# A change to a kernel

A Trainium2 kernel in raw Bass. Each change is traced through the code before it is run; then its result is given, and at the end why.

## The inputs

From the reference program:

~~~python
D_MODEL = 1024
BATCH = 1
SEQ = 2048
DEPTH = 1
CTX_LEN = 256
GRID_W = 64
MIX_WIDTH = D_MODEL
CONV_WIDTH = MIX_WIDTH // 2
RG_WIDTH = MIX_WIDTH - CONV_WIDTH
CONV_K = 31
CONV_PAD = (CONV_K - 1) // 2
RG_CONV_K = 4
RG_PAD_L = RG_CONV_K // 2
RG_PAD_R = RG_CONV_K - 1 - RG_PAD_L
RG_HEADS = 8
RG_HEAD_DIM = RG_WIDTH // RG_HEADS
RG_C = 8.0
FFN_DIM = ((11 * D_MODEL // 4 + 127) // 128) * 128
FFN_CONV_K = 3
N_MOD = 6
LN_EPS = 1e-5
DEEPNORM_ALPHA = (2.0 * DEPTH) ** 0.25
DEEPNORM_BETA = (8.0 * DEPTH) ** -0.25
COL_CONV_GATE = CONV_WIDTH
COL_RG_X = 2 * CONV_WIDTH
COL_RG_GATE = 2 * CONV_WIDTH + RG_WIDTH
IN_COLS = 2 * CONV_WIDTH + 2 * RG_WIDTH
kernel_name = "hybrid_conformer_rglru_dit_trunk"
_drawn_inputs = setup_inputs
def setup_inputs(seed: int = 0) -> dict:
    key = jax.random.key(seed)
    ks = jax.random.split(key, 28)
    f32 = jnp.float32
    L, D, F = DEPTH, D_MODEL, FFN_DIM
    def nrm(k, shape, scale):
        return jax.random.normal(k, shape, f32) * scale
    a8 = jax.random.uniform(ks[17], (L, 2, RG_WIDTH), f32, 0.9, 0.999)
    s = a8 ** (1.0 / RG_C)
    rg_lambda = jnp.log(s) - jnp.log1p(-s)
    return {
        "x": nrm(ks[0], (BATCH, SEQ, D), 1.0),
        "c": nrm(ks[1], (BATCH, D), 1.0),
        "ctx": nrm(ks[2], (BATCH, CTX_LEN, D), 1.0),
        "c_ctx": nrm(ks[3], (D,), 1.0),
        "w_ada": nrm(ks[4], (L, D, N_MOD * D), 0.5 * D ** -0.5),
        "b_ada": nrm(ks[5], (L, N_MOD * D), 0.02),
        "w_in": nrm(ks[6], (L, D, IN_COLS), D ** -0.5),
        "conv_w": nrm(ks[7], (L, CONV_K, CONV_WIDTH), CONV_K ** -0.5),
        "conv_b": nrm(ks[8], (L, CONV_WIDTH), 0.02),
        "conv_ln_g": 1.0 + nrm(ks[9], (L, CONV_WIDTH), 0.02),
        "conv_ln_b": nrm(ks[10], (L, CONV_WIDTH), 0.02),
        "rg_conv_w": nrm(ks[11], (L, RG_CONV_K, RG_WIDTH), RG_CONV_K ** -0.5),
        "rg_conv_b": nrm(ks[12], (L, RG_WIDTH), 0.02),
        "rg_wa": nrm(ks[13], (L, 2, RG_HEADS, RG_HEAD_DIM, RG_HEAD_DIM), RG_HEAD_DIM ** -0.5),
        "rg_ba": nrm(ks[14], (L, 2, RG_WIDTH), 0.02),
        "rg_wx": nrm(ks[15], (L, 2, RG_HEADS, RG_HEAD_DIM, RG_HEAD_DIM), RG_HEAD_DIM ** -0.5),
        "rg_bx": nrm(ks[16], (L, 2, RG_WIDTH), 0.02),
        "rg_lambda": rg_lambda,
        "w_out": nrm(ks[18], (L, MIX_WIDTH, D), DEEPNORM_BETA * MIX_WIDTH ** -0.5),
        "ln1_g": 1.0 + nrm(ks[19], (L, D), 0.02),
        "ln1_b": nrm(ks[20], (L, D), 0.02),
        "ffn_up": nrm(ks[21], (L, D, 2 * F), D ** -0.5),
        "ffn_dw": nrm(ks[22], (L, FFN_CONV_K, FFN_CONV_K, 2 * F), 1.0 / FFN_CONV_K),
        "ffn_dw_b": nrm(ks[23], (L, 2 * F), 0.02),
        "ffn_down": nrm(ks[24], (L, F, D), DEEPNORM_BETA * F ** -0.5),
        "ln2_g": 1.0 + nrm(ks[25], (L, D), 0.02),
        "ln2_b": nrm(ks[26], (L, D), 0.02),
    }
def setup_inputs(seed=0):
    import zlib
    import numpy as np
    out = dict(_drawn_inputs(seed))
    spreads = {}
    factors = {'ctx': 7.147,
     'conv_b': 8.0,
     'conv_ln_g': 43.922,
     'conv_ln_b': 38.064,
     'rg_conv_b': 8.514,
     'rg_ba': 64.0,
     'rg_bx': 44.101,
     'ln1_g': 7.598,
     'ln1_b': 7.908,
     'ffn_dw_b': 23.384,
     'ln2_g': 22.794,
     'ln2_b': 22.195,
     'c_ctx': 4.469}
    for name, (base, spread) in spreads.items():
        noise = np.random.default_rng([zlib.crc32(name.encode()), seed]).standard_normal(out[name].shape)
        drawn = base * np.exp(spread * noise) if base else spread * noise
        out[name] = jnp.asarray(drawn.astype(out[name].dtype))
    for name, factor in factors.items():
        out[name] = (out[name] * factor).astype(out[name].dtype)
    return out
~~~

## The kernel

This version passes the check below. Parts that the changes do not touch are left out, as marked.

~~~python
from contextlib import ExitStack
import concourse.bass as bass
from concourse import mybir
P = 128
D = 1024
T = 2048
TC = 256
GRID_W = 64
ROWS = T // GRID_W
KT = D // P
CH = 512
NC = T // CH
CW = 512
GT = CW // P
F = 2816
NP = F // P
# ... lines 17 to 28 left out
ACT = mybir.ActivationFunctionType
ADA_G = 6
PJ_CONV, PJ_CONVB, PJ_RG, PJ_RGB, PJ_GB, PJ_TH, PJ_EX = 0, 31, 32, 36, 37, 41, 43
PJ_N = 45
TAP_N = 20
# ... lines 34 to 40 stand in the diff
W_HCTX = 0
W_RXP = W_HCTX + KT * TC
RXP = RG_L + TC + RG_R + RG_L + T + RG_R
W_SLOT = W_RXP + RXP
NSLOT = 3
W_XR = W_SLOT + NSLOT * D
W_TR = W_XR + TC + T
W_TI = W_TR + TC + T
W_S = W_TI + TC + T
W_G = W_S + TC + T
W_UP = W_G + T
UP = PAD + T + PAD
W_GW = W_UP + UP
W_LAND = W_GW + 4 * P
W_N = W_LAND + 2 * D
# ... lines 56 to 59 left out
F_YUB = F_YUA + T
F_ACTA = F_YUB + T
F_YG = F_ACTA + T
F_ACT16 = F_YG + T
F_UP16 = F_ACT16 + 2 * T
F_DOWN16 = F_UP16 + 2 * D
NI = NP // 2
NG = NC * KT
DB = 3
SCALE_TOP = (200 << 23)
# ... lines 70 to 77 stand in the diff
        def sem(name):
            return cx.enter_context(nc.semaphore(name))
        stream = sb("stream", [P, KT, T])
# ... lines 81 to 87 stand in the diff
        mean_of_model = sb("mean_of_model", [P, P])
        pj_now = sb("pj_now", [P, PJ_N])
        sp = sb("sp", [P, 5, GT, 2])
        g1s = sb("g1s", [P, KT])
        g2s = sb("g2s", [P, KT])
        h2_scale = sb("h2_scale", [P, KT])
        h2_bias = sb("h2_bias", [P, KT])
        eps_now = sb("eps_now", [P, 2])
        g2_now = sb("g2_now", [P, KT])
        tap_now = sb("tap_now", [P, 2, TAP_N])
        w_sumsq = sb("w_sumsq", [P, 2])
        act_sumsq = sb("act_sumsq", [P, 2])
        h2_sumsq = sb("h2_sumsq", [P, 2])
        bound_junk = sb("bound_junk", [P, 2, KT])
        half_bits = sb("half_bits", [P, 1], I32)
        up_scale = sb("up_scale", [P, 1], I32)
        down_scale = sb("down_scale", [P, 1], I32)
        act_scale = sb("act_scale", [P, 1], I32)
        h2_pow = sb("h2_pow", [P, 1], I32)
        up_inv = sb("up_inv", [P, 2], I32)
        down_inv = sb("down_inv", [P, 1], I32)
        act_inv = sb("act_inv", [P, 1], I32)
        h2_inv = sb("h2_inv", [P, 1], I32)
        ps = cx.enter_context(nc.psum_tensor("ps", [P, 8, CH], F32))
        def par_of(name):
            at, n = COLS[name]
# ... lines 114 to 120 stand in the diff
        streamc = stream[:].rearrange("p k (n f) -> p k n f", f=CH)
        sidec = side[:].rearrange("p k (n f) -> p k n f", f=CH)
# ... lines 123 to 128 stand in the diff
        rxp = area(W_RXP, RXP)
        LAT0 = RG_L + TC + RG_R
        rx_ctx = rxp[:, RG_L:RG_L + TC]
        rx_lat = rxp[:, LAT0 + RG_L:LAT0 + RG_L + T]
        xr = area(W_XR, TC + T)
        tr, ti, sq = area(W_TR, TC + T), area(W_TI, TC + T), area(W_S, TC + T)
        gelu_rg = area(W_G, T)
        upad = area(W_UP, UP)
        wo_at = [W_HCTX, W_HCTX + D, W_RXP, W_RXP + D, W_SLOT, W_SLOT + D, W_SLOT + 2 * D, W_XR]
        wo = [area(a, D) for a in wo_at]
        lsq = area(W_TR, KT * CH).rearrange("p (k f) -> p k f", f=CH)
        lsum, lsqs, lr0, lr = (area(W_TR + (KT + i) * CH, CH) for i in range(4))
        csq = area(W_UP, GT * CH).rearrange("p (k f) -> p k f", f=CH)
        cr0, cr = area(W_XR + D, CH), area(W_XR + D + CH, CH)
        h2_f32 = [area(W_TR + (KT + 4) * CH, CH), area(W_GW, CH)]
        ln1_scratch = (lsq, lsum, lsqs, lr0, lr)
        side16 = side[:].bitcast(F16).rearrange("p k (n two f) -> p k n two f", two=2, f=CH)
        def pair16(at, n):
            return area(at, 2 * n).bitcast(F16).rearrange("p (q two f) -> p q two f", two=2, f=n)
        zu = area(F_ZU, ZR * ZC).rearrange("p (r c) -> p r c", c=ZC)
        zg = area(F_ZG, ZR * ZC).rearrange("p (r c) -> p r c", c=ZC)
        yu = [area(F_YUA, T), area(F_YUB, T)]
        yg = area(F_YG, T)
        act = [area(F_ACTA, T), yu[1]]
        act16, up16, down16 = pair16(F_ACT16, T), pair16(F_UP16, D), pair16(F_DOWN16, D)
        land = [area(W_LAND, D), area(W_LAND + D, D)]
        lsq2 = area(F_ZU, KT * CH).rearrange("p (k f) -> p k f", f=CH)
        ln2_scratch = (lsq2,) + tuple(area(F_YUA + i * CH, CH) for i in range(4))
        par_loaded = sem("par_loaded")
        ctx_loaded = sem("ctx_loaded")
        gatew_loaded = sem("gatew_loaded")
        stored = sem("stored")
        consts = sem("consts")
# ... lines 162 to 169 stand in the diff
        h_odd = sem("h_odd")
        hctx_ready = sem("hctx_ready")
        jp_ready = sem("jp_ready")
        cg_mm = sem("cg_mm")
# ... lines 174 to 181 left out
        gate_evac = sem("gate_evac")
# ... lines 183 to 221 left out
        land_u_loaded = sem("land_u_loaded")
        land_g_loaded = sem("land_g_loaded")
# ... lines 224 to 241 left out
        h2_lo = sem("h2_lo")
        out_ready = sem("out_ready")
        ada_loaded = [sem(f"ada_loaded{i}") for i in range(4)]
        x_loaded = [sem(f"x_loaded{i}") for i in range(NC)]
# ... lines 246 to 256 stand in the diff
        before = {}
        for q in range(NSLOT):
            for i, u in enumerate(loads[q]):
                before[u] = (loads[q][i - 1], i > 0)
        nth = {u: loads[SLOT[u]].index(u) + 1 for u in USES}
        N_IN = {"cv": 0, "cg": GT, "rx": 2 * GT, "rg": 3 * GT}
# ... lines 263 to 268 stand in the diff
                   .then_inc(ada_loaded[i], 16)
            def load_slot(u, j, first):
                prev, same = before[u]
                if same:
                    sp_.wait_ge(*used(prev, j))
                elif not first:
                    sp_.wait_ge(*used(prev, j - 1))
                if u[:3] == "ada":
                    src = w_ada[2 * KT + j * KT + int(u[3:])]
                else:
                    src = w_in[N_IN[u] + j]
                sp_.dma_start(slot[SLOT[u]], src).then_inc(slot_loaded[SLOT[u]], 16)
            load_slot("cg", 0, True)
            load_slot("cv", 0, True)
            for n in range(NC):
                sp_.dma_start(streamc[:, :, n, :], xT[:, :, n * CH:(n + 1) * CH].rearrange("k p t -> p k t"))\
                   .then_inc(x_loaded[n], 16)
            sp_.dma_start(h_ctx, ctxT).then_inc(ctx_loaded, 16)
            def mixer_loads(j, first):
                if not first:
                    load_slot("cg", j, first)
                    load_slot("cv", j, first)
                load_slot("rx", j, first)
# ... lines 292 to 303 stand in the diff
                mixer_loads(j, False)
            sp_.wait_ge(rx_mm, 5 * GT)
            for m in (0, 1):
                sp_.dma_start(wo[m], w_out[m]).then_inc(wo_loaded[m], 16)
            sp_.wait_ge(rg_tap, 8 * GT)
            for m in (2, 3):
                sp_.dma_start(wo[m], w_out[m]).then_inc(wo_loaded[m], 16)
            sp_.wait_ge(rg_mm, NC * GT)
            for m in (4, 5, 6):
                sp_.dma_start(wo[m], w_out[m]).then_inc(wo_loaded[m], 16)
            for n in range(NC):
                sp_.dma_start(streamc[:, :, n, :], xT[:, :, n * CH:(n + 1) * CH].rearrange("k p t -> p k t"))\
# ... lines 316 to 321 stand in the diff
                    sp_.dma_start(land[q], src).then_inc(done, 16)
            def ffn_loads(i, last):
                land_pair(w_up[2 * i + 1], w_up[NP + 2 * i + 1], 3 * i + 1)
                land_pair(w_down[2 * i], w_down[2 * i + 1], 3 * i + 2)
                if not last:
                    land_pair(w_up[2 * i + 2], w_up[NP + 2 * i + 2], 3 * i + 3)
                    sp_.wait_ge(conv_g, 8 * (2 * i + 1))
                    sp_.dma_start(tap_now[:, 0, :], ffn_taps[2 * i + 2]).then_inc(tap_a_loaded, 16)
                    sp_.wait_ge(conv_g, 8 * (2 * i + 2))
                    sp_.dma_start(tap_now[:, 1, :], ffn_taps[2 * i + 3]).then_inc(tap_b_loaded, 16)
            ffn_loads(0, False)
            with sp_.Fori(1, NI - 1) as i:
                ffn_loads(i, False)
            ffn_loads(NI - 1, True)
            for n in range(NC):
                sp_.wait_ge(out_ready, KT * (n + 1))
                sp_.dma_start(outT[:, :, n * CH:(n + 1) * CH].rearrange("k p t -> p k t"), streamc[:, :, n, :])\
                   .then_inc(stored, 16)
# ... lines 340 to 353 stand in the diff
                    if evac is not None:
                        pe.wait_ge(evac, evac_at + n)
                    if u == "cg" and first:
                        pe.wait_ge(h_even, KT // 2 * (n + 1))
                        pe.wait_ge(h_odd, KT // 2 * (n + 1))
                    for k in range(KT):
                        mm = pe.matmul(ps[:, n, :], slot[SLOT[u]][:, k * P:(k + 1) * P], streamc[:, k, n, :],
                                       start=(k == 0), stop=(k == KT - 1))
                    mm.then_inc(done, 1)
            def gates(j, d, first):
                for i in range(10):
# ... lines 365 to 372 stand in the diff
            def mixer(j, first):
                tile("cg", j, first, None if first else rg_evac, 4 * j - 3, cg_mm)
                tile("cv", j, first, cg_evac, 4 * j + 1, cv_mm)
                pe.wait_ge(slot_loaded[2], 16 * (len(loads[2]) * j + nth["rx"]))
                if first:
                    pe.wait_ge(hctx_ready, KT)
                else:
                    pe.wait_ge(gate_evac, 20 * j - 3)
                for k in range(KT):
                    mm = pe.matmul(ps[:, 4, 0:TC], slot[2][:, k * P:(k + 1) * P], h_ctx[:, k, :],
# ... lines 383 to 399 stand in the diff
                    pe.wait_ge(rx_evac, 5)
                gates(j, 0, first)
                tile("rg", j, first, rx_evac, 5 * j + 2, rg_mm)
                gates(j, 1, first)
            mixer(0, True)
            with pe.Fori(1, GT) as j:
                mixer(j, False)
            def sum_pair(sumsq, col, squared, at, done):
                pe.wait_ge(squared, at)
                pe.matmul(ps[:, 7, col:col + 1], mean_of_model[:], sumsq[:, 0:1], start=True, stop=False)
                pe.matmul(ps[:, 7, col:col + 1], mean_of_model[:], sumsq[:, 1:2], start=False, stop=True)\
                  .then_inc(done, 1)
            def conv_stats(n, which):
                src = sidec[:, 0:GT, n, :] if which == 0 else csq
                for c in range(GT):
                    mm = pe.matmul(ps[:, 4 + which, :], mean_of_group[:], src[:, c, :],
                                   start=(c == 0), stop=(c == GT - 1))
                mm.then_inc((cmean_mm, cvar_mm)[which], 1)
            def chunk(n, conv, out, norm, first=False):
                for m in range(KT):
                    if out:
                        if first:
                            pe.wait_ge(wo_loaded[m], 16)
# ... lines 423 to 428 left out
                        for k in range(KT):
                            kk = (k + GT) % KT
                            mm = pe.matmul(ps[:, m % 4, :], wo[m][:, kk * P:(kk + 1) * P], sidec[:, kk, n, :],
                                           start=(k == 0), stop=(k == KT - 1))
                        mm.then_inc(out_mm, 1)
# ... lines 434 to 437 left out
                    if m == 1 and norm:
                        pe.wait_ge(psum_step, (KT - 1) * (n))
                        pe.matmul(ps[:, 6, :], mean_of_model[:], lsum, start=True, stop=True).then_inc(mean_mm, 1)
# ... lines 441 to 445 left out
                    if m == 4 and norm:
                        pe.wait_ge(qsum_step, (KT - 1) * (n))
                        pe.matmul(ps[:, 7, :], mean_of_model[:], lsqs, start=True, stop=True).then_inc(var_mm, 1)
            pe.wait_ge(consts, 2)
            pe.wait_ge(gate_evac, 20 * GT)
# ... lines 451 to 457 left out
            with pe.Fori(1, NC - 1) as n:
                chunk(n, True, True, True)
            chunk(NC - 1, False, True, True)
            def products(out, w16, x16, start, stop):
                for q, (a, b) in enumerate(((0, 0), (0, 1), (1, 0))):
                    mm = pe.matmul(out, w16[:, a], x16[:, b], start=start and q == 0, stop=stop and q == 2)
                return mm
            def up(i, q, n, first):
# ... lines 466 to 473 left out
                for k in range(KT):
                    mm = products(ps[:, n, :], up16[:, q % 2, :, k * P:(k + 1) * P], side16[:, k, n],
                                  k == 0, k == KT - 1)
                mm.then_inc(up_mm, 1)
            def down(i, g):
# ... lines 479 to 483 left out
                for q in range(2):
                    mm = products(ps[:, 4 + g % DB, :],
                                  down16[:, q, :, m * P:(m + 1) * P], act16[:, q, :, n * CH:(n + 1) * CH],
                                  q == 0, q == 1)
                mm.then_inc(down_mm, 1)
            def ffn(i, first, last):
                for n in range(NC):
                    up(i, 0, n, first)
                    if first and n == 0:
                        pe.wait_ge(psum_step, (KT - 1) * NC)
                        pe.matmul(ps[:, 6, :], mean_of_model[:], lsum, start=True, stop=True).then_inc(mean_mm, 1)
                    if first and n == 1:
                        pe.wait_ge(qsum_step, (KT - 1) * NC)
                        pe.matmul(ps[:, 7, :], mean_of_model[:], lsqs, start=True, stop=True).then_inc(var_mm, 1)
# ... lines 498 to 519 left out
            with pe.Fori(1, NI - 1) as i:
# ... lines 521 to 523 left out
            for n in range(NC + 1):
# ... lines 525 to 530 left out
                    pe.wait_ge(lnewton, 4 * (NC + n - 1))
                if n > 0:
                    pe.wait_ge(psum_step, (KT - 1) * (NC + n))
                    pe.matmul(ps[:, 0, :], mean_of_model[:], ln2_scratch[1], start=True, stop=True).then_inc(mean_mm, 1)
                    pe.wait_ge(qsum_step, (KT - 1) * (NC + n))
# ... lines 536 to 548 stand in the diff
            def unit(j, d):
                q = 2 * j + d
                a.wait_ge(gate_evac, 20 * j + 10 * d + 5)
                a.activation(sq, tr, ACT.Tanh, scale=pj_now[:, PJ_TH + d:PJ_TH + d + 1],
                             bias=pj_now[:, PJ_TH + d:PJ_TH + d + 1]).then_inc(rg_act, 1)
# ... lines 554 to 557 left out
            def gates(j, d, first):
                if not (first and d == 0):
                    a.wait_ge(unit_done, 2 * j + d)
                for i in range(10):
                    a.wait_ge(gate_mm, 20 * j + 10 * d + i + 1)
                    at, n = (0, TC) if i % 5 == 0 else (TC + (i % 5 - 1) * CH, CH)
                    dst = (tr, ti)[i // 5]
# ... lines 565 to 570 stand in the diff
                        a.wait_ge(rg_tap, 8 * j)
                    a.wait_ge(cg_mm, 4 * j + n + 1)
                    a.activation(rx_lat[:, n * CH:(n + 1) * CH], ps[:, n, :], ACT.Sigmoid).then_inc(cg_evac, 1)
# ... lines 574 to 591 stand in the diff
            def chunk(n, conv, norm, later=True):
                if conv:
                    if n != -1:
                        a.wait_ge(cvar_mm, n + 1)
# ... lines 596 to 604 left out
                if conv:
                    a.wait_ge(cvar_mm, n + 2)
                    a.activation(cr0, ps[:, 5, :], ACT.Ln, bias=eps_now[:, 0:1]).then_inc(clog, 1)
                    a.wait_ge(clog, n + 2)
                    a.activation(cr0, cr0, ACT.Exp, scale=-0.5).then_inc(cexp, 1)
                    for c in range(GT):
                        a.wait_ge(cnorm, GT * (n + 1) + c + 1)
                        a.activation(sidec[:, c, n + 1, :], sidec[:, c, n + 1, :], ACT.Silu, scale=cln_g[:, c:c + 1],
# ... lines 613 to 629 left out
            def rstd_guess(n, bank, lr0):
                a.wait_ge(var_mm, n)
                a.activation(lr0, ps[:, bank, :], ACT.Ln, bias=eps_now[:, 1:2]).then_inc(llog, 1)
                a.wait_ge(llog, n)
                a.activation(lr0, lr0, ACT.Exp, scale=-0.5).then_inc(lexp, 1)
            def square_pair(p, junk):
                for q, loaded in enumerate((land_u_loaded, land_g_loaded)):
                    a.wait_ge(loaded, 16 * (p + 1))
                    a.activation(junk[:, 0, q].bitcast(BF16), land[q], ACT.Square,
                                 accum_out=w_sumsq[:, q:q + 1]).then_inc(w_square, 1)
            def high_part(x16, q, scale, ready, at):
                a.wait_ge(ready, at)
                a.activation(x16[:, q, 0], land[q], ACT.Copy, scale=scale[:].bitcast(F32))
                a.activation(land[q], land[q], ACT.Copy, scale=scale[:].bitcast(F32)).then_inc(w_hi, 1)
            chunk(-1, True, False)
            a.wait_ge(prep_step, AFFINE_STEP)
            a.activation(bound_junk[:, 0], h2_scale[:], ACT.Square, scale=float(D) ** 0.5,
                         accum_out=h2_sumsq[:, 0:1]).then_inc(bound_sq, 1)
            a.activation(bound_junk[:, 1], h2_bias[:], ACT.Square, accum_out=h2_sumsq[:, 1:2]).then_inc(bound_sq, 1)
# ... lines 649 to 653 left out
            with a.Fori(2, NC - 1) as n:
# ... lines 655 to 675 left out
            def square_act(i, t):
                a.wait_ge((act_a_done, act_b_done)[t], i + 1)
                a.activation(act16[:, t, 0].bitcast(BF16), act[t], ACT.Square,
                             accum_out=act_sumsq[:, t:t + 1]).then_inc(act_square, 1)
            def high_acts(i):
                a.wait_ge(act_scale_step, 5 * i + 3)
                for t in range(2):
                    a.activation(act16[:, t, 0], act[t], ACT.Copy, scale=act_scale[:].bitcast(F32)).then_inc(act_hi, 1)
# ... lines 684 to 747 left out
            with a.Fori(1, NI - 1) as i:
# ... lines 749 to 764 left out
        def _(v):
            v.wait_ge(par_loaded, 16)
# ... lines 767 to 775 left out
            def link(i):
                nonlocal c
                c += 1
                i.then_inc(prep_step, 1)
                v.wait_ge(prep_step, c)
            v.wait_ge(prep, 2)
            e, r, r2, acc, neg = (sp[:, i] for i in (1, 0, 2, 3, 4))
            link(v.tensor_scalar(r2, e, 2.0, None, ALU.add))
            link(v.reciprocal(acc, r2))
            link(v.tensor_tensor(r, e, acc, ALU.mult))
            link(v.tensor_tensor(r2, r, r, ALU.mult))
            link(v.tensor_scalar(acc, r2, 1.0 / 17, 1.0 / 15, ALU.mult, ALU.add))
            for odd in (13, 11, 9, 7, 5, 3, 1):
                link(v.tensor_tensor(acc, acc, r2, ALU.mult))
                link(v.tensor_scalar(acc, acc, 1.0 / odd, None, ALU.add))
            link(v.tensor_tensor(acc, acc, r, ALU.mult))
            link(v.tensor_scalar(neg, neg, 0.0, 0.5, ALU.max, ALU.mult))
# ... lines 793 to 809 stand in the diff
                                ALU.mult, ALU.add).then_inc(hctx_ready, 1)
            def conv_taps(j, lo, hi):
                for k in range(lo, hi):
                    if k == 0:
                        v.wait_ge(jp_ready, j + 1)
                        v.wait_ge(cv_evac, NC * (j + 1))
                        i = v.tensor_scalar(side[:, j, :], upad[:, 0:T], pj_now[:, 0:1],
                                            pj_now[:, PJ_CONVB:PJ_CONVB + 1], ALU.mult, ALU.add)
                    else:
                        v.wait_ge(conv_tap, CONV_K * j + k)
                        i = v.scalar_tensor_tensor(out=side[:, j, :], in0=upad[:, k:k + T], scalar=pj_now[:, k:k + 1],
                                                   in1=side[:, j, :], op0=ALU.mult, op1=ALU.add)
                    i.then_inc(conv_tap, 1)
            def rg_conv(j):
                for k in range(RG_K):
                    w, b = pj_now[:, PJ_RG + k:PJ_RG + k + 1], pj_now[:, PJ_RGB:PJ_RGB + 1]
                    for half, (dst, src) in enumerate(((xr[:, TC:TC + T], rxp[:, LAT0 + k:LAT0 + k + T]),
                                                       (xr[:, 0:TC], rxp[:, k:k + TC]))):
                        if k == 0:
                            i = v.tensor_scalar(dst, src, w, b, ALU.mult, ALU.add)
                        else:
                            v.wait_ge(rg_tap, 8 * j + 2 * (k - 1) + half + 1)
                            i = v.scalar_tensor_tensor(out=dst, in0=src, scalar=w, in1=dst, op0=ALU.mult, op1=ALU.add)
                        i.then_inc(rg_tap, 1)
            def unit(j, d):
                q = 2 * j + d
                v.wait_ge(gate_evac, 20 * j + 10 * d + 10)
                v.scalar_tensor_tensor(out=ti, in0=ti, scalar=1.0, in1=xr, op0=ALU.add, op1=ALU.mult)\
                 .then_inc(unit_step, 1)
                v.wait_ge(rg_act, 3 * (q + 1))
                v.scalar_tensor_tensor(out=sq, in0=tr, scalar=1.0, in1=sq, op0=ALU.add, op1=ALU.mult)\
# ... lines 841 to 845 left out
                if d == 0:
                    v.tensor_tensor_scan(out=ti[:, 0:TC], data0=tr[:, 0:TC], data1=sq[:, 0:TC], initial=0.0,
                                         op0=ALU.mult, op1=ALU.add).then_inc(unit_step, 1)
                    v.wait_ge(unit_step, 4 * q + 4)
                    v.tensor_tensor_scan(out=side[:, GT + j, :], data0=tr[:, TC:], data1=sq[:, TC:],
                                         initial=ti[:, TC - 1:TC], op0=ALU.mult, op1=ALU.add).then_inc(unit_done, 1)
                else:
                    v.tensor_tensor_scan(out=ti[:, 0:TC][:, back], data0=tr[:, 0:TC][:, back],
                                         data1=sq[:, 0:TC][:, back], initial=0.0,
                                         op0=ALU.mult, op1=ALU.add).then_inc(unit_step, 1)
                    v.wait_ge(unit_step, 4 * q + 4)
                    v.tensor_tensor_scan(out=ti[:, TC:][:, back], data0=tr[:, TC:][:, back],
                                         data1=sq[:, TC:][:, back], initial=ti[:, 0:1],
                                         op0=ALU.mult, op1=ALU.add).then_inc(scan_step, 1)
                    v.wait_ge(scan_step, j + 1)
                    v.wait_ge(unit_done, 2 * j + 1)
                    v.tensor_tensor(side[:, GT + j, :], side[:, GT + j, :], ti[:, TC:], ALU.add)\
# ... lines 863 to 867 left out
            def mixer(j, first):
# ... lines 869 to 871 left out
                for n in range(NC):
                    v.wait_ge(cg_evac, NC * j + n + 1)
                    v.wait_ge(cv_mm, NC * j + n + 1)
                    v.tensor_tensor(upad[:, PAD + n * CH:PAD + (n + 1) * CH], ps[:, n, :],
                                    rx_lat[:, n * CH:(n + 1) * CH], ALU.mult).then_inc(cv_evac, 1)
# ... lines 877 to 888 stand in the diff
                mixer(j, False)
            v.wait_ge(mod_done, GT + 1)
            link(v.tensor_scalar(g1s[:], mods[:, 0, :], 1.0 / ALPHA, None, ALU.mult))
            link(v.tensor_scalar(g2s[:], mods[:, 3, :], 1.0 / ALPHA, None, ALU.mult))
            link(v.tensor_scalar(mods[:, 2, :], mods[:, 2, :], 1.0, None, ALU.add))
            link(v.tensor_tensor(h2_scale[:], ln_g[1], mods[:, 2, :], ALU.mult))
            link(v.tensor_tensor(h2_bias[:], ln_b[1], mods[:, 2, :], ALU.mult))
            link(v.tensor_tensor(h2_bias[:], h2_bias[:], mods[:, 1, :], ALU.add))
            assert c == AFFINE_STEP, c
            def scale_of(col, top, scale, inv, done, at):
                v.tensor_scalar(half_bits[:], ps[:, 7, col:col + 1].bitcast(I32), 1, None, ALU.logical_shift_right)\
                 .then_inc(done, 1)
                v.wait_ge(done, at + 1)
                v.tensor_scalar(scale[:], half_bits[:], -1.0, float(top), ALU.mult, ALU.add).then_inc(done, 1)
# ... lines 903 to 905 left out
                v.tensor_scalar(inv, scale[:], -1.0, float(INVERSE), ALU.mult, ALU.add).then_inc(done, 1)
# ... lines 907 to 913 left out
            def newton(var, eps, r0, r, done, base, nth_guess, guess):
                v.wait_ge(guess, nth_guess)
                v.scalar_tensor_tensor(out=r, in0=var, scalar=eps, in1=r0, op0=ALU.add, op1=ALU.mult).then_inc(done, 1)
# ... lines 917 to 919 left out
                v.tensor_scalar(r, r, -0.5, 1.5, ALU.mult, ALU.add).then_inc(done, 1)
# ... lines 921 to 923 left out
            def ln_sub(q, n, bank):
                v.wait_ge(mean_mm, q + 1)
                for m in range(KT):
                    v.tensor_tensor(streamc[:, m, n, :], streamc[:, m, n, :], ps[:, bank, :], ALU.subtract)\
                     .then_inc(lsub, 1)
            def ln_mul(q, n, bank, lr0=lr0, lr=lr):
                newton(ps[:, bank, :], eps_now[:, 1:2], lr0, lr, lnewton, 4 * q, q + 1, lexp)
                for m in range(KT):
                    v.tensor_tensor(streamc[:, m, n, :], streamc[:, m, n, :], lr, ALU.mult).then_inc(lnorm, 1)
            def chunk(n, conv, out, norm, first=False):
                for m in range(KT):
                    if out:
# ... lines 936 to 939 left out
                        v.scalar_tensor_tensor(out=streamc[:, m, n, :], in0=ps[:, m % 4, :], scalar=g1s[:, m:m + 1],
                                               in1=streamc[:, m, n, :], op0=ALU.mult, op1=ALU.add)\
                         .then_inc(out_evac, 1)
                    if m == 0 and conv:
                        v.wait_ge(cmean_mm, n + 2)
                        for c_ in range(GT):
                            v.tensor_tensor(sidec[:, c_, n + 1, :], sidec[:, c_, n + 1, :], ps[:, 4, :], ALU.subtract)\
# ... lines 947 to 949 left out
                    if m == 3 and conv:
                        newton(ps[:, 5, :], eps_now[:, 0:1], cr0, cr, cnewton, 4 * (n + 1), n + 2, cexp)
# ... lines 952 to 967 left out
            def tap3(i, q, k):
# ... lines 969 to 977 left out
                v.scalar_tensor_tensor(out=y3, in0=z[:, dr:dr + ROWS, dc:dc + GRID_W],
                                       scalar=tap_now[:, q // 2, c_:c_ + 1],
                                       in1=y3, op0=ALU.mult, op1=ALU.add).then_inc(done, 1)
# ... lines 981 to 993 left out
            def add_down(i, g):
# ... lines 995 to 999 left out
                v.scalar_tensor_tensor(out=streamc[:, m, n, :], in0=ps[:, 4 + g % DB, :], scalar=g2_now[:, m:m + 1],
                                       in1=streamc[:, m, n, :], op0=ALU.mult, op1=ALU.add)\
# ... lines 1002 to 1033 left out
            with v.Fori(1, NI - 1) as i:
# ... lines 1035 to 1051 left out
        def _(g):
            g.memset(mean_of_group[:], 1.0 / CW).then_inc(consts, 1)
            g.memset(mean_of_model[:], 1.0 / D).then_inc(consts, 1)
            g.memset(upad[:, 0:PAD], 0.0).then_inc(pads, 1)
            g.memset(upad[:, PAD + T:], 0.0).then_inc(pads, 1)
# ... lines 1057 to 1062 stand in the diff
                    g.wait_ge(mean_mm, q)
                for m in range(1, KT):
                    g.wait_ge(src_ready, base + KT * n + m + 1)
                    if m > 1:
                        g.wait_ge(psum_step, (KT - 1) * q + m - 1)
                    a = streamc[:, 0, n, :] if m == 1 else lsum
                    i = g.tensor_tensor(lsum, a, streamc[:, m, n, :], ALU.add)
# ... lines 1070 to 1072 left out
                for m in range(1, KT):
# ... lines 1074 to 1077 left out
                    i = g.tensor_tensor(lsqs, a, lsq[:, m, :], ALU.add)
# ... lines 1079 to 1084 left out
            def low_part(x16, q, nth_):
                g.wait_ge(w_hi, nth_ + 1)
                g.tensor_tensor(x16[:, q, 1], land[q], x16[:, q, 0], ALU.subtract).then_inc(w_lo, 1)
# ... lines 1088 to 1091 left out
            with g.Fori(1, NC) as n:
# ... lines 1093 to 1110 left out
            with g.Fori(1, NI - 1) as i:
# ... lines 1112 to 1116 left out
def _tiles(w, rows, cols):
    return w.reshape(rows, P, cols, P).transpose(2, 1, 0, 3).reshape(cols, P, rows * P)
def _col(v):
    return v.reshape(-1, P).T
def kernel(x, c, ctx, c_ctx, w_ada, b_ada, w_in, conv_w, conv_b, conv_ln_g, conv_ln_b, rg_conv_w, rg_conv_b,
           rg_wa, rg_ba, rg_wx, rg_bx, rg_lambda, w_out, ln1_g, ln1_b, ffn_up, ffn_dw, ffn_dw_b, ffn_down,
           ln2_g, ln2_b):
    import concourse.bacc as bacc
    import numpy as np
    from concourse.bass_utils import run_bass_kernel_spmd
    A = np.asarray
    x, c, ctx, c_ctx = A(x), A(c), A(ctx), A(c_ctx)
    par = np.zeros((P, NPAR), x.dtype)
    def put(name, a):
        at, n = COLS[name]
        par[:, at:at + n] = np.ascontiguousarray(a).reshape(P, n)
    put("b_ada", _col(A(b_ada)[0]))
    pj = np.zeros((P, GT, PJ_N), x.dtype)
    pj[:, :, PJ_CONV:PJ_CONVB] = A(conv_w)[0].reshape(CONV_K, GT, P).transpose(2, 1, 0)
    pj[:, :, PJ_CONVB] = _col(A(conv_b)[0])
    pj[:, :, PJ_RG:PJ_RGB] = A(rg_conv_w)[0].reshape(RG_K, GT, P).transpose(2, 1, 0)
    pj[:, :, PJ_RGB] = _col(A(rg_conv_b)[0])
    for d in range(2):
        pj[:, :, PJ_GB + 2 * d] = _col(A(rg_ba)[0, d])
        pj[:, :, PJ_GB + 2 * d + 1] = _col(A(rg_bx)[0, d])
        pj[:, :, PJ_TH + d] = _col(A(rg_lambda)[0, d])
    put("pj", pj)
    for name, a in (("cln_g", conv_ln_g), ("cln_b", conv_ln_b), ("ln1_g", ln1_g), ("ln1_b", ln1_b),
                    ("ln2_g", ln2_g), ("ln2_b", ln2_b)):
        put(name, _col(A(a)[0]))
# ... lines 1147 to 1153 stand in the diff
            w2 = w[0, d].reshape(GT, 2, 64, 64)
            for h in range(2):
                gate[:, 64 * h:64 * h + 64, 2 * d + g, 64 * h:64 * h + 64] = w2[:, h]
    arrays = {
# ... lines 1158 to 1170 stand in the diff
    for name, a in arrays.items():
        feeds[name] = np.ascontiguousarray(a)
        args.append(nc.dram_tensor(name, a.shape, F32, kind="ExternalInput").ap())
    args.append(nc.dram_tensor("outT", (KT, P, T), F32, kind="ExternalOutput").ap())
    hybrid_layer(nc, *args)
    r = run_bass_kernel_spmd(nc, [feeds], core_ids=[0])
    out = np.asarray(r.results[0]["outT"]).reshape(D, T).T
    return np.ascontiguousarray(out).reshape(1, T, D)
~~~

## The check

Each version is built for the chip and then run in the instruction-level simulator with its race detector on. The run must end, and the outputs must be finite and agree with the reference within bounds. A version can fail by a data race, a semaphore race, a deadlock, NaN or inf, wrong values, a read of memory that it has not written, or a refusal by the build. The simulator fills memory that was never written with NaN and refuses most reads of bytes that still belong to an earlier tile.

## Change 1, to the kernel above

~~~diff
--- before.py
+++ after.py
@@ -34,7 +34,7 @@
 COLS = {}
 _at = 0
 for _name, _n in (("b_ada", ADA_G * KT), ("pj", GT * PJ_N), ("cln_g", GT), ("cln_b", GT), ("ln1_g", KT),
-                  ("ln1_b", KT), ("ln2_g", KT), ("ln2_b", KT), ("c", KT * 2)):
+                  ("ln1_b", KT), ("ln2_g", KT), ("ln2_b", KT)):
     COLS[_name] = (_at, _n)
     _at += _n
 NPAR = _at
@@ -70,8 +70,8 @@
 SCALE_TOP_DOUBLE = (199 << 23)
 EXPONENT = 0x7F800000
 INVERSE = (254 << 23)
-def hybrid_layer(nc, xT, ctxT, par, w_ada, w_in, w_gate, w_out, w_up, w_down, ffn_taps, outT):
-    AFFINE_STEP = 36
+def hybrid_layer(nc, xT, ctxT, par, w_ada, w_in, w_gate, w_out, w_up, w_down, ffn_taps, c_rows, outT):
+    AFFINE_STEP = 37
     with ExitStack() as cx:
         def sb(name, shape, dtype=F32):
             return cx.enter_context(nc.sbuf_tensor(name, shape, dtype))
@@ -81,7 +81,8 @@
         side = sb("side", [P, KT, T])
         work = sb("work", [P, W_N])
         pars = sb("pars", [P, NPAR])
-        silu_c = sb("silu_c", [P, KT, 2])
+        mod_raw = sb("mod_raw", [P, 2 * KT, 2])
+        ada_sum = sb("ada_sum", [P, KT])
         mod0 = sb("mod0", [P, 2, KT, 2])
         mods = sb("mods", [P, 4, KT])
         mean_of_group = sb("mean_of_group", [P, P])
@@ -114,7 +115,6 @@
             return pars[:, at:at + n]
         b_ada = par_of("b_ada").rearrange("p (g k) -> p g k", k=KT)
         pj = par_of("pj").rearrange("p (j c) -> p j c", c=PJ_N)
-        cvec = par_of("c").rearrange("p (k c) -> p k c", c=2)
         cln_g, cln_b = par_of("cln_g"), par_of("cln_b")
         ln_g = {1: par_of("ln1_g"), 2: par_of("ln2_g")}
         ln_b = {1: par_of("ln1_b"), 2: par_of("ln2_b")}
@@ -123,6 +123,9 @@
         ada_w = side[:].rearrange("p k (t c) -> p (k t) c", c=D)
         def area(at, n):
             return work[:, at:at + n]
+        silu_rows = area(W_LAND, 2 * D).rearrange("p (c k) -> p c k", k=D)
+        ada_junk = [area(W_TR + i * D, D) for i in range(4)]
+        ada_prod = [area(W_TI + TC + T + i * D, D) for i in range(2)]
         h_ctx = area(W_HCTX, KT * TC).rearrange("p (k t) -> p k t", t=TC)
         slot = [area(W_SLOT + s * D, D) for s in range(NSLOT)]
         gate_w = area(W_GW, 4 * P).rearrange("p (g m) -> p g m", m=P)
@@ -162,8 +165,14 @@
         pads = sem("pads")
         prep_step = sem("prep_step")
         scan_step = sem("scan_step")
+        rows_loaded = sem("rows_loaded")
         silu_done = sem("silu_done")
-        ada_mm = sem("ada_mm")
+        ada_c = sem("ada_c")
+        ada_ctx_prod = sem("ada_ctx_prod")
+        ada_ctx_sum = sem("ada_ctx_sum")
+        ada_prod_done = sem("ada_prod_done")
+        ada_sum_done = sem("ada_sum_done")
+        ctx_mod_done = sem("ctx_mod_done")
         mod_done = sem("mod_done")
         prep = sem("prep")
         h_even = sem("h_even")
@@ -246,11 +255,11 @@
         xr_loaded = [sem(f"x_again{i}") for i in range(NC)]
         slot_loaded = [sem(f"slot_loaded{i}") for i in range(NSLOT)]
         wo_loaded = [sem(f"wo_loaded{i}") for i in range(KT)]
-        USES = ["cg", "cv", "rx"] + [f"ada{t}" for t in range(KT)] + ["rg"]
-        SLOT = {"cg": 0, "cv": 1, "rx": 2, "rg": 2} | {f"ada{t}": t % 3 for t in range(KT)}
+        USES = ["cg", "cv", "rx", "rg"] + [f"ada{t}" for t in range(KT)]
+        SLOT = {"cg": 0, "cv": 1, "rx": 2, "rg": 0} | {f"ada{t}": 1 + t % 2 for t in range(KT)}
         def used(u, j):
             if u[:3] == "ada":
-                return ada_mm, 1 + KT * j + int(u[3:]) + 1
+                return ada_sum_done, KT * j + int(u[3:]) + 1
             mm, n = {"cg": (cg_mm, NC), "cv": (cv_mm, NC), "rx": (rx_mm, NC + 1), "rg": (rg_mm, NC)}[u]
             return mm, n * (j + 1)
         loads = [[u for u in USES if SLOT[u] == q] for q in range(NSLOT)]
@@ -263,6 +272,7 @@
         block = cx.enter_context(nc.Block())
         @block.sync
         def _(sp_):
+            sp_.dma_start(silu_rows, c_rows).then_inc(rows_loaded, 16)
             sp_.dma_start(pars[:], par).then_inc(par_loaded, 16)
             for i in range(4):
                 sp_.dma_start(ada_w[:, 4 * i:4 * i + 4, :], w_ada[4 * i:4 * i + 4].rearrange("t p c -> p t c"))\
@@ -292,12 +302,10 @@
                 if not first:
                     sp_.wait_ge(gate_mm, 20 * j)
                 sp_.dma_start(gate_w, w_gate[j]).then_inc(gatew_loaded, 16)
+                load_slot("rg", j, first)
                 for t in range(KT):
                     load_slot(f"ada{t}", j, first)
-                load_slot("rg", j, first)
             mixer_loads(0, True)
-            sp_.dma_start(land[0], w_up[0]).then_inc(land_u_loaded, 16)
-            sp_.dma_start(land[1], w_up[NP]).then_inc(land_g_loaded, 16)
             sp_.dma_start(tap_now[:, 0, :], ffn_taps[0]).then_inc(tap_a_loaded, 16)
             sp_.dma_start(tap_now[:, 1, :], ffn_taps[1]).then_inc(tap_b_loaded, 16)
             with sp_.Fori(1, GT) as j:
@@ -316,6 +324,9 @@
                    .then_inc(xr_loaded[n], 16)
             sp_.wait_ge(unit_done, 2 * GT)
             sp_.dma_start(wo[7], w_out[7]).then_inc(wo_loaded[7], 16)
+            sp_.wait_ge(ada_sum_done, KT * GT)
+            sp_.dma_start(land[0], w_up[0]).then_inc(land_u_loaded, 16)
+            sp_.dma_start(land[1], w_up[NP]).then_inc(land_g_loaded, 16)
             def land_pair(src_u, src_g, p):
                 for q, (src, done) in enumerate(((src_u, land_u_loaded), (src_g, land_g_loaded))):
                     sp_.wait_ge(w_lo, 2 * (p - 1) + q + 1)
@@ -340,14 +351,6 @@
             sp_.wait_ge(stored, 16 * NC)
         @block.tensor
         def _(pe):
-            pe.wait_ge(silu_done, 1)
-            for t in range(2 * KT):
-                if t % 4 == 0:
-                    pe.wait_ge(ada_loaded[t // 4], 16)
-                for k in range(KT):
-                    mm = pe.matmul(ps[:, 7, 2 * t:2 * t + 2], ada_w[:, t, k * P:(k + 1) * P], silu_c[:, k, :],
-                                   start=(k == 0), stop=(k == KT - 1))
-            mm.then_inc(ada_mm, 1)
             def tile(u, j, first, evac, evac_at, done):
                 pe.wait_ge(slot_loaded[SLOT[u]], 16 * (len(loads[SLOT[u]]) * j + nth[u]))
                 for n in range(NC):
@@ -365,8 +368,6 @@
                     q = 10 * d + i
                     if not (first and q < 4):
                         pe.wait_ge(gate_evac, 20 * j + q - 3)
-                    if q == 3:
-                        pe.wait_ge(mod_done, j + 2)
                     at, n = (0, TC) if i % 5 == 0 else (TC + (i % 5 - 1) * CH, CH)
                     pe.matmul(ps[:, 4 + q % 4, 0:n], gate_w[:, 2 * d + i // 5, :], xr[:, at:at + n],
                               start=True, stop=True).then_inc(gate_mm, 1)
@@ -383,17 +384,6 @@
                                    start=(k == 0), stop=(k == KT - 1))
                 mm.then_inc(rx_mm, 1)
                 tile("rx", j, first, cv_evac, 4 * j + 1, rx_mm)
-                if not first:
-                    pe.wait_ge(gate_evac, 20 * j)
-                else:
-                    pe.wait_ge(mod_done, 1)
-                for t in range(KT):
-                    u = f"ada{t}"
-                    pe.wait_ge(slot_loaded[SLOT[u]], 16 * (len(loads[SLOT[u]]) * j + nth[u]))
-                    for k in range(KT):
-                        mm = pe.matmul(ps[:, 7, t:t + 1], slot[SLOT[u]][:, k * P:(k + 1) * P], silu_c[:, k, 0:1],
-                                       start=(k == 0), stop=(k == KT - 1))
-                    mm.then_inc(ada_mm, 1)
                 pe.wait_ge(gatew_loaded, 16 * (j + 1))
                 pe.wait_ge(rg_tap, 8 * (j + 1))
                 if first:
@@ -536,13 +526,21 @@
                     pe.matmul(ps[:, 1, :], mean_of_model[:], ln2_scratch[2], start=True, stop=True).then_inc(var_mm, 1)
         @block.scalar
         def _(a):
-            a.wait_ge(par_loaded, 16)
-            a.activation(silu_c[:], cvec, ACT.Silu).then_inc(silu_done, 1)
+            a.wait_ge(rows_loaded, 16)
+            a.activation(silu_rows, silu_rows, ACT.Silu).then_inc(silu_done, 1)
             a.wait_ge(prep, 1)
             a.activation(sp[:, 1], sp[:, 0], ACT.Exp, scale=-1.0).then_inc(prep, 1)
+            def ctx_sum(t):
+                a.wait_ge(ada_ctx_prod, t + 1)
+                a.activation(ada_prod[t % 2], ada_prod[t % 2], ACT.Copy, accum_out=mod_raw[:, t, 1:2])\
+                 .then_inc(ada_ctx_sum, 1)
+            for t in range(KT + 2):
+                ctx_sum(t)
             a.wait_ge(mod_done, 1)
             for n in range(NC):
                 a.wait_ge(x_loaded[n], 16)
+                for t in range(KT + 2 + 2 * n, min(KT + 4 + 2 * n, 2 * KT)):
+                    ctx_sum(t)
                 for k in range(0, KT, 2):
                     a.activation(streamc[:, k, n, :], streamc[:, k, n, :], ACT.Identity, scale=mod0[:, 1, k, 0:1],
                                  bias=mod0[:, 0, k, 0:1]).then_inc(h_even, 1)
@@ -565,6 +563,11 @@
                     g = PJ_GB + 2 * d + i // 5
                     a.activation(dst[:, at:at + n], ps[:, 4 + (10 * d + i) % 4, 0:n], ACT.Tanh, scale=0.5,
                                  bias=pj_now[:, g:g + 1]).then_inc(gate_evac, 1)
+            def ada_sums(j, lo, hi):
+                for t in range(lo, hi):
+                    s_ = slot[SLOT[f"ada{t}"]]
+                    a.wait_ge(ada_prod_done, KT * j + t + 1)
+                    a.activation(s_, s_, ACT.Copy, accum_out=ada_sum[:, t:t + 1]).then_inc(ada_sum_done, 1)
             def mixer(j, first):
                 for n in range(NC):
                     if not first and n == 0:
@@ -574,18 +577,25 @@
                 a.wait_ge(rx_mm, 5 * j + 1)
                 a.activation(rx_ctx, ps[:, 4, 0:TC], ACT.Copy).then_inc(rx_evac, 1)
                 for n in range(NC):
+                    if n == 2:
+                        if not first:
+                            a.wait_ge(mod_done, j + 1)
+                        ada_sums(j, 0, 1)
                     a.wait_ge(cv_evac, 4 * j + n + 1)
                     a.wait_ge(rx_mm, 5 * j + n + 2)
                     a.activation(rx_lat[:, n * CH:(n + 1) * CH], ps[:, n, :], ACT.Copy).then_inc(rx_evac, 1)
                 a.wait_ge(jp_ready, j + 1)
                 gates(j, 0, first)
                 unit(j, 0)
+                ada_sums(j, 1, 3)
                 for n in range(NC):
                     a.wait_ge(rg_mm, 4 * j + n + 1)
                     a.activation(gelu_rg[:, n * CH:(n + 1) * CH], ps[:, n, :], ACT.Gelu_apprx_tanh)\
                      .then_inc(rg_evac, 1)
+                    ada_sums(j, 3 + n, 4 + n)
                 gates(j, 1, first)
                 unit(j, 1)
+                ada_sums(j, 7, 8)
             mixer(0, True)
             with a.Fori(1, GT) as j:
                 mixer(j, False)
@@ -793,17 +803,27 @@
             link(v.tensor_tensor(acc, acc, neg, ALU.add))
             link(v.tensor_scalar(pj[:, :, PJ_EX:PJ_EX + 2], acc, -8.0, None, ALU.mult))
             link(v.tensor_scalar(pj[:, :, PJ_TH:PJ_TH + 2], acc, 4.0, None, ALU.mult))
-            v.wait_ge(ada_mm, 1)
-            for cc in range(2):
-                link(v.tensor_tensor(mod0[:, :, :, cc], ps[:, 7, 0:4 * KT].rearrange("p (g k c) -> p g k c", k=KT, c=2)[:, :, :, cc],
-                                     b_ada[:, 0:2, :], ALU.add))
-            v.tensor_scalar(mod0[:, 1], mod0[:, 1], 1.0, None, ALU.add).then_inc(mod_done, 1)
+            raw = mod_raw[:].rearrange("p (g k) c -> p g k c", k=KT)
+            v.wait_ge(silu_done, 1)
+            for t in range(2 * KT):
+                if t % 4 == 0:
+                    v.wait_ge(ada_loaded[t // 4], 16)
+                if t > 3:
+                    v.wait_ge(ada_c, t - 3)
+                v.scalar_tensor_tensor(out=ada_junk[t % 4], in0=ada_w[:, t, :], scalar=1.0, in1=silu_rows[:, 0, :],
+                                       op0=ALU.mult, op1=ALU.mult, accum_out=mod_raw[:, t, 0:1]).then_inc(ada_c, 1)
+            v.wait_ge(ada_c, 2 * KT)
+            link(v.tensor_tensor(mod0[:, :, :, 0], raw[:, :, :, 0], b_ada[:, 0:2, :], ALU.add))
+            v.tensor_scalar(mod0[:, 1, :, 0], mod0[:, 1, :, 0], 1.0, None, ALU.add).then_inc(mod_done, 1)
             v.wait_ge(mod_done, 1)
             for n in range(NC):
                 v.wait_ge(x_loaded[n], 16)
                 for k in range(1, KT, 2):
                     v.tensor_scalar(streamc[:, k, n, :], streamc[:, k, n, :], mod0[:, 1, k, 0:1],
                                     mod0[:, 0, k, 0:1], ALU.mult, ALU.add).then_inc(h_odd, 1)
+            v.wait_ge(ada_ctx_sum, 2 * KT)
+            link(v.tensor_tensor(mod0[:, :, :, 1], raw[:, :, :, 1], b_ada[:, 0:2, :], ALU.add))
+            link(v.tensor_scalar(mod0[:, 1, :, 1], mod0[:, 1, :, 1], 1.0, None, ALU.add))
             v.wait_ge(ctx_loaded, 16)
             for k in range(KT):
                 v.tensor_scalar(h_ctx[:, k, :], h_ctx[:, k, :], mod0[:, 1, k, 1:2], mod0[:, 0, k, 1:2],
@@ -877,12 +897,12 @@
                 conv_taps(j, 0, 13)
                 v.wait_ge(rx_evac, 5 * (j + 1))
                 rg_conv(j)
-                v.wait_ge(ada_mm, 1 + KT * (j + 1))
-                v.tensor_tensor(mods[:, j, :], ps[:, 7, 0:KT], b_ada[:, 2 + j, :], ALU.add).then_inc(mod_done, 1)
                 conv_taps(j, 13, 20)
                 unit(j, 0)
                 conv_taps(j, 20, CONV_K)
                 unit(j, 1)
+                v.wait_ge(ada_sum_done, KT * (j + 1))
+                v.tensor_tensor(mods[:, j, :], ada_sum[:], b_ada[:, 2 + j, :], ALU.add).then_inc(mod_done, 1)
             v.wait_ge(pads, 5)
             mixer(0, True)
             with v.Fori(1, GT) as j:
@@ -1057,6 +1077,21 @@
             g.memset(rxp[:, 0:RG_L], 0.0).then_inc(pads, 1)
             g.memset(rxp[:, RG_L + TC:LAT0 + RG_L], 0.0).then_inc(pads, 1)
             g.memset(rxp[:, LAT0 + RG_L + T:], 0.0).then_inc(pads, 1)
+            g.wait_ge(silu_done, 1)
+            for t in range(2 * KT):
+                if t % 4 == 0:
+                    g.wait_ge(ada_loaded[t // 4], 16)
+                if t > 1:
+                    g.wait_ge(ada_ctx_sum, t - 1)
+                g.tensor_tensor(ada_prod[t % 2], ada_w[:, t, :], silu_rows[:, 1, :], ALU.mult).then_inc(ada_ctx_prod, 1)
+            def ada_products(j):
+                for t in range(KT):
+                    u = f"ada{t}"
+                    g.wait_ge(slot_loaded[SLOT[u]], 16 * (len(loads[SLOT[u]]) * j + nth[u]))
+                    g.tensor_tensor(slot[SLOT[u]], slot[SLOT[u]], silu_rows[:, 0, :], ALU.mult).then_inc(ada_prod_done, 1)
+            ada_products(0)
+            with g.Fori(1, GT) as j:
+                ada_products(j)
             def sums(q, n, src_ready, base, first=False, scratch=ln1_scratch):
                 lsq, lsum, lsqs = scratch[:3]
                 if not first:
@@ -1147,7 +1182,6 @@
     taps = np.zeros((P, NP, 2, 10), x.dtype)
     taps[:, :, :, 0:9] = A(ffn_dw)[0].reshape(9, 2, NP, P).transpose(3, 2, 1, 0)
     taps[:, :, :, 9] = A(ffn_dw_b)[0].reshape(2, NP, P).transpose(2, 1, 0)
-    put("c", np.stack([_col(c[0]), _col(c_ctx)], axis=-1))
     gate = np.zeros((GT, P, 4, P), x.dtype)
     for d in range(2):
         for g, w in enumerate((A(rg_wa), A(rg_wx))):
@@ -1158,13 +1192,14 @@
         "xT": x[0].T.reshape(KT, P, T),
         "ctxT": ctx[0].T.reshape(KT, P, TC).transpose(1, 0, 2),
         "par": par,
-        "w_ada": _tiles(A(w_ada)[0], KT, ADA_G * KT),
+        "w_ada": A(w_ada)[0].T.reshape(ADA_G * KT, P, D),
         "w_in": _tiles(A(w_in)[0], KT, 4 * GT),
         "w_gate": gate,
         "w_out": _tiles(A(w_out)[0], KT, KT),
         "w_up": _tiles(A(ffn_up)[0], KT, 2 * NP),
         "w_down": A(ffn_down)[0].reshape(NP, P, D),
         "ffn_taps": taps.transpose(1, 0, 2, 3).reshape(NP, P, TAP_N),
+        "c_rows": np.broadcast_to(np.stack([c[0], c_ctx]), (P, 2, D)),
     }
     nc = bacc.Bacc("TRN2", target_bir_lowering=False, num_devices=1, dynamic_dma_scratch_size=64)
     feeds, args = {}, []
~~~

### Trace

1. The hunks, in order.
- `COLS` loses `"c"`, so `NPAR` drops by 16 columns.
- The signature gains `c_rows`, and `AFFINE_STEP` goes from 36 to 37.
- `silu_c` goes; `mod_raw` [P,16,2] and `ada_sum` [P,8] arrive. The net growth is tens of bytes.
- `silu_rows` lies at W_LAND, `ada_junk` at W_TR, `ada_prod` at W_TI+TC+T, which is W_S.
- `ada_mm` is replaced by six semaphores, and `rows_loaded` is added.
- `USES`/`SLOT`: rg moves to slot 0; ada tiles alternate over slots 1 and 2; `used` for ada is now `ada_sum_done`.
- SP: the rg load precedes the ada loads, and the first `land` loads move after `wo[7]`.
- PE: all ada matmuls go, with their `mod_done` and `gate_evac` waits. PSUM bank 7 loses these writers.
- ACT: Silu of rows, `ctx_sum`, `ada_sums`.
- DVE: 16 accumulating products, the context column of `mod0`, and `mods` moved to the end of `mixer`.
- GpSimd: context products and `ada_products`.
- Host: row-major `w_ada`, and `c_rows`.

2. Layout and counts. `A(w_ada)[0].T.reshape(48, P, D)` puts output channel 128t+p on partition p of row t. Its product with a silu row, summed over D, is `mod[t]`, matching `_col` of the bias. Before, `mod0` took two links; now it takes one link, then two for the context column, so 36 becomes 37. That agrees with `AFFINE_STEP`.

3. Prologue. Is `mod_raw` complete before use? DVE writes column 0 for t=0..15 and waits `ada_c` 16. ACT calls `ctx_sum` for t=0..9, then 10,11, 12,13, 14,15, and none at n=3, giving 16; DVE waits `ada_ctx_sum` 16 before reading column 1. GpSimd at t=2 waits `ada_ctx_sum` 1 before reusing `ada_prod[0]`; ACT waits `ada_ctx_prod` t+1. There is no cycle. `ada_junk` reuse at t=4 waits `ada_c` 1. The four junk areas end at W_TR+4096, inside tr+ti (4608); the two products take 2048 of sq's 2304.

4. Does `conv_taps` overwrite `side` while `ada_w` is still read there? It runs on DVE after `v.wait_ge(ada_ctx_sum, 2 * KT)`. That count implies all 16 GpSimd products, and `ada_c` 16 covers the DVE ones. This closes.

5. Slot lists. loads[0]=[cg,rg], loads[1]=[cv,ada0,2,4,6], loads[2]=[rx,ada1,3,5,7]. At j=0, rg waits `cg_mm` 4, ada0 waits `cv_mm` 4, ada1 waits `rx_mm` 5, ada2 waits `ada_sum_done` 1, and ada7 waits 6. At j=1, cg waits `rg_mm` 4, cv waits `ada_sum_done` 7, rx waits 8. Every reload therefore follows the last consumer of that slot, and each slot count of 16 is consumed before the next load in it.

6. Could ACT block? At n=2 it waits for ada0's product. SP issues ada0 after `gate_mm` 20j, `cg_mm` and `cv_mm` 4(j+1); PE's cv tile needs only `cg_evac`, which ACT finished earlier. For j≥1, `mod_done` j+1 comes from DVE's end of j-1 after `ada_sum_done` 8j, which ACT reached at `ada_sums(j-1, 7, 8)`, at the end of its trip j-1. ada1 needs `rx_mm` 5(j+1), whose PE tiles wait on `cv_evac`, not on ACT's later rx evacuations. The calls cover t=0, 1–2, 3–6, 7. No cycle appears, and `ada_sum` is not overwritten before it is read.

7. `land`: the first loads over `silu_rows` wait `ada_sum_done` 32, which implies the last GpSimd product. The DVE readers ended before `mod_done` 1, for which ACT waited. This closes.

8. What else overwrites the slots at the tail? `wo_at` places wo[4], wo[5], wo[6] at W_SLOT, W_SLOT+D, W_SLOT+2D, exactly slots 0, 1, 2. They are guarded by `sp_.wait_ge(rg_mm, NC * GT)`, that is 16. Before the change PE read every ada tile ahead of the rg tile, so `rg_mm` 16 covered them. Now the ada readers are GpSimd and ACT.

9. Run j=3. SP issues ada6 into slot 1 after `ada_sum_done` 29 and ada7 into slot 2 after 30. It then waits `rx_mm` 20, `rg_tap` 32 and `rg_mm` 16, and issues wo[4], wo[5], wo[6]. None of these waits mentions `slot_loaded`, `ada_prod_done` or `ada_sum_done` beyond 30.

10. Could `rg_mm` 16 imply that ada6 and ada7 are consumed? PE's rg tile waits slot 0 and `rx_evac`, never an ada event. In ACT's loop, n=3 waits `rg_mm` 16, evacuates, and only then runs `ada_sums(j, 6, 7)`; ada7's sum follows `gates(j, 1)` and `unit(j, 1)`. So the guard is a condition that ACT meets before the last two sums, not after them.

11. Slot 2: the ada7 DMA and the wo[6] DMA write the same bytes from one queue with no wait on the first's completion. The Trainium skill's DMA page states that two DMAs through the same engine are not ordered, and that only the completion semaphore orders them. GpSimd's in-place product on ada7 and ACT's rewrite of slot 2 are likewise unordered with wo[6]. Slot 1 has the same fault: wo[5] against GpSimd's and ACT's in-place writes for ada6.

12. Does the later `sp_.wait_ge(ada_sum_done, KT * GT)` help? It stands after wo[7], so it protects `land` only. wo[4] in slot 0 is safe, since rg is the only late user there.

13. Forecast. The unordered writes to slots 1 and 2 are present on every schedule, because no semaphore chain joins ada6/ada7 consumption to the wo[5]/wo[6] issue. Wrong `mods` or output weights could follow, but the race detector should meet the overlapping accesses first. No earlier build, deadlock or NaN fault was found in the printed lines.

Verdict before the run: it fails with a data race (chance of passing: 4 in 100).

### Result

The version failed with a data race.

~~~text
RaceCondition: Single-core race (core 0)
WRITE(work) without proper synchronization with prior op WRITE(work) which is Activation instruction #208, but this WRITE is only synchronized with Activation instructions through #206. The current op is SDMA packets on HWDGE queue of SP (qSPDynamicHW) engines 0,1,2,3,4,5,6,7,8,9,10,11,12,13,14,15 (#70 on engine 0).
Prior Instruction I-3640 : ACT Activation wait:S[ada_prod_done]>=R[Activation_tmp_3637] out=[dt.float32@work_set+5382:[[23332, 128], [1, 1024]], dt.float32@ada_sum_set+6:[[8, 128], [1, 1]]] in=[dt.float32@work_set+5382:[[23332, 128], [1, 1024]], 0, 1, 0] func=ActivationFunctionType.Copy  update:S[ada_sum_done]++1
Current Instruction I-234 :  SP DMACopy out=[dt.float32@work_set+5382:[[23332, 128], [1, 1024]]] in=[dt.float32@w_out_set+655360:[[1024, 128], [1, 1024]]] queue=qSPDynamicHW mode=Copy oob_is_err=True cce_op=AluOpType.bypass single_packet=False ant_dge_precooked=True  update:S[wo_loaded5]+=16
~~~

## Trying a fix

Steps 8 to 11 found it. The current write at `work_set+5382` is `wo[5]` on slot 1 (`wo_loaded5`); prior ACT #208 writes there and `ada_sum_set+6`, the ada6 sum. SP's wait covers only #206. Waiting for all 32 sums before `wo[4]` to `wo[6]` also mends slot 2.

~~~diff
--- before.py
+++ after.py
@@ -318,4 +318,5 @@
                 sp_.dma_start(wo[m], w_out[m]).then_inc(wo_loaded[m], 16)
             sp_.wait_ge(rg_mm, NC * GT)
+            sp_.wait_ge(ada_sum_done, KT * GT)
             for m in (4, 5, 6):
                 sp_.dma_start(wo[m], w_out[m]).then_inc(wo_loaded[m], 16)
~~~

`ada_sum_done` 32 follows ACT's last in-place write, which waits for GpSimd's last product, which waits for the ada7 load. Both slots are then free. The mixer's last sums need only loads that SP has already issued, so the wait adds no cycle, and the count is reached exactly. No space changes. The remaining risk is a fault in the tail or the FFN that the first run never reached, or an accuracy slip in the modulation. Chance of passing: 88 in 100.

The patched version passed the check.

The pass confirms the order against ada6's and ada7's users in the simulator; the patched version was not run on a chip. The wait cures both slots but adds more order than they need: wo[4], whose slot 0 was already safe, and the reloads of `streamc` now also wait for all 32 sums, so their overlap with the last gates and unit is given up. The later wait before `land` is now redundant.

## Why change 1 failed

The waits ahead of a reload guard it against other engines only if, taken together and directly or through a chain, they imply that every earlier reader and writer of those bytes on those engines is done. Here `rg_mm` 16 comes before the last two sums, because ACT meets the same count before them. The code decides this; the Trainium skill's architecture page adds that engines synchronize only through semaphores. Before the change, PE read the ada tiles ahead of rg in its own order.

A chip could be harmed (not run): ACT's in-place copy can overwrite weights, or weights can enter the sum.

The trace in hindsight. Steps 8 to 10 decided it. Step 6 is false where it says "PE's cv tile needs only `cg_evac`": `tile` first waits `slot_loaded` for cv, whose load at j≥1 waits `ada_sum_done` 8j-1. ACT reached that in the earlier trip, so no cycle follows. The counts 37, 29, 30 and 32 recompute correctly.

The message reported slot 1 alone; slot 2's fault in step 11 follows from the code, and the one wait of the patched version covers both. The pass settles in the simulator the doubts about the prologue, the tail's `land` loads and deadlock. The verdict did not rest on left-out lines.

To carry over. When the reader of a shared buffer moves to another engine, recheck every later overwrite of that buffer, including reuse under another name, whose guard counted the old engine's progress.
